# A change to a kernel

A Trainium2 kernel in raw Bass. Each change is traced through the code before it is run; then its result is given, and at the end why.

## The inputs

From the reference program:

~~~python
D_MODEL = 1024
BATCH = 1
SEQ = 1024
DEPTH = 1
DEC_BATCH = 8
DEC_SEQ = 8
PAST_LEN = 2048
PAGE_SIZE = 128
N_HEADS = 8
N_KV_HEADS = 2
REP = N_HEADS // N_KV_HEADS
HEAD_DIM = 64
ATTN_WIDTH = N_HEADS * HEAD_DIM
KV_WIDTH = N_KV_HEADS * HEAD_DIM
WINDOW = 128
ATTN_BLOCK = WINDOW
ROT_DIM = HEAD_DIM // 4
ROPE_THETA = 500000.0
NEG_INF = -1e30
SSM_WIDTH = D_MODEL - ATTN_WIDTH
SSM_GROUP = 16
N_SSM_GROUPS = SSM_WIDTH // SSM_GROUP
SSM_STATE = 64
IN_WIDTH = ATTN_WIDTH + 2 * KV_WIDTH + SSM_WIDTH
PEER_HEADS = 8
N_KEYS = 128
N_EXPERTS = N_KEYS * N_KEYS
PEER_TOPK = 16
PEER_QDIM = 256
PEER_HALF = PEER_QDIM // 2
PEER_CHUNK = 128
RMS_EPS = 1e-5
kernel_name = 'hymba_swa_s5_peer_step'
~~~

The reference program's inputs, by name, type and shape:

~~~text
x_prompt: float32 [1, 1024, 1024]
x_sample: float32 [8, 8, 1024]
cache_k: float32 [1, 8, 128, 2, 64]
cache_v: float32 [1, 8, 128, 2, 64]
state_ssm_re: float32 [1, 8, 32, 64]
state_ssm_im: float32 [1, 8, 32, 64]
norm_mix: float32 [1, 1024]
w_in: float32 [1, 1024, 1280]
b_in: float32 [1, 1280]
attn_sinks: float32 [1, 8]
ssm_lam_re: float32 [1, 32, 64]
ssm_lam_im: float32 [1, 32, 64]
ssm_log_step: float32 [1, 32]
ssm_b_re: float32 [1, 32, 64, 16]
ssm_b_im: float32 [1, 32, 64, 16]
ssm_c_re: float32 [1, 32, 16, 64]
ssm_c_im: float32 [1, 32, 16, 64]
ssm_d: float32 [1, 512]
ssm_w_glu: float32 [1, 512, 512]
ssm_b_glu: float32 [1, 512]
norm_attn_out: float32 [1, 512]
norm_ssm_out: float32 [1, 512]
w_out: float32 [1, 1024, 1024]
norm_ffn: float32 [1, 1024]
peer_w_query: float32 [1, 1024, 2048]
peer_sub_keys: float32 [1, 8, 2, 128, 128]
peer_u: float32 [1, 16384, 1024]
peer_v: float32 [1, 16384, 1024]
norm_final: float32 [1024]
~~~

## The kernel

This version passes the check below. Parts that the changes do not touch are left out, as marked.

~~~python
from contextlib import ExitStack
import concourse.bass as bass
import numpy as np
from concourse import mybir
F32 = mybir.dt.float32
U32 = mybir.dt.uint32
ALU = mybir.AluOpType
ACT = mybir.ActivationFunctionType
AX = mybir.AxisListType
P = 128
D = 1024
KD = D // P
SEQ, NB, DEC = 1024, 8, 8
NS_ROWS = NB * DEC
PT = SEQ // P
ROWS_PAD = (PT + 1) * P
assert 2 * NS_ROWS == P
PAST = 2048
HEADS, KV, REP, HD = 8, 2, 4, 64
AW = HEADS * HD
W = 128
ROT = HD // 4
HALF = ROT // 2
SW = D - AW
# ... lines 25 to 30 left out
IN_W = AW + 2 * KV * HD + SW
U_COL = AW + 2 * KV * HD
# ... lines 33 to 35 left out
SCALE = HD ** -0.5
# ... lines 37 to 41 left out
class Count:
    def __init__(self, sem, step=1):
        self.sem, self.step = sem, step
        self.first = 2 if step == 1 else 1
    def prime(self, eng):
        assert self.step == 1
        eng.sem_inc(self.sem, 1)
    def mark(self, ins):
        ins.then_inc(self.sem, 16 if self.step >= 16 else 1)
    def of(self, eng, t):
        if isinstance(t, int) and t + self.first <= 0:
            return
        eng.wait_ge(self.sem, (t + self.first) * self.step)
    def held(self, eng, t):
        self.of(eng, t)
        eng.nop(nofuse=True)
class Steps:
    def __init__(self, sem):
        self.sem, self.n = sem, 0
    def mark(self, ins):
        self.n += 1
        ins.then_inc(self.sem, 1)
        return self.n
    def chain(self, eng, ins):
        self.mark(ins)
        eng.wait_ge(self.sem, self.n)
class Core:
    def __init__(self, nc, ctx, sems):
        self.nc, self.ctx, self.sems = nc, ctx, sems
    def sb(self, name, shape, dt=F32):
        return self.ctx.enter_context(self.nc.sbuf_tensor(name, shape, dt))
    def ps(self, name, shape):
        return self.ctx.enter_context(self.nc.psum_tensor(name, shape, F32))
    def sem(self, name):
        self.sems.append(self.nc.alloc_semaphore(name=name))
        return self.sems[-1]
    def count(self, name, step=1):
        return Count(self.sem(name), step)
    def steps(self, name):
        return Steps(self.sem(name))
def bcast(ap, n, dim):
    shape = list(ap.shape)
    return ap.unsqueeze(dim).to_broadcast(shape[:dim] + [n] + shape[dim:])
def mix_tokens(nc, sems, a, s, shared):
    with ExitStack() as ctx:
        c = Core(nc, ctx, sems)
        w_in = c.sb("w_in", [P, KD, IN_W])
        w_top, g_attn, ident, half = shared.w_top, shared.g_attn, shared.ident, shared.half
        b_in = c.sb("b_in", [P, IN_W])
# ... lines 91 to 96 stand in the diff
        xT = c.sb("xT", [P, KD, P])
        pj = c.sb("pj", [P, 2, IN_W])
        rt = c.sb("rt", [P, 4, HEADS + KV, HALF])
        qT = c.sb("qT", [P, REP, P])
        kT = c.sb("kT", [P, 2, P])
        vb = c.sb("vb", [P, 2, P])
        sc = c.sb("sc", [P, HEADS, 2 * W])
        pr = c.sb("pr", [P, HEADS, 2 * W])
        ptr = c.sb("ptr", [P, 2 * HEADS, P])
        at = c.sb("at", [P, AW])
        at2 = c.sb("at2", [P, AW])
        aT = c.sb("aT", [P, AW // P, P])
        small = c.sb("small_a", [P, 8, HEADS])
        stat = c.sb("stat_a", [P, 8])
        mx, nm, sd, es, rs, den, rden = (small[:, i, :] for i in range(7))
        ssx, msx, rsx, ssa, msa, rsa = (stat[:, i:i + 1] for i in range(6))
        PJ = c.ps("PJ", [P, 3, 512])
        SC = c.ps("SC", [P, 4, 2, 2 * W])
# ... lines 115 to 124 stand in the diff
                 "qkT_done scored maxed shifted probs_done p_turned ptr_act ptr_dve weighed at_done "
# ... lines 126 to 170 stand in the diff
                    k[n].prime(pool)
                def rstd(t, src, ms, out, width, ready, mid, done):
                    ready.held(pool, t)
# ... lines 174 to 184 stand in the diff
                    pool.tensor_tensor(rt[:, 1], x2, sin, ALU.mult)
                    pool.tensor_tensor(rt[:, 2], x2, cos, ALU.mult)
                    k["rope_mul"].mark(pool.tensor_tensor(rt[:, 3], x1, sin, ALU.mult))
# ... lines 188 to 222 stand in the diff
                    for h in range(HEADS):
# ... lines 224 to 247 stand in the diff
                        ins = nc.vector.tensor_tensor(
# ... lines 249 to 283 stand in the diff
                    k["at_done"].mark(nc.vector.tensor_tensor(
                        at[:].rearrange("p (h d) -> p h d", d=HD), X[:].rearrange("p (h d) -> p h d", d=HD),
                        bcast(rden, HD, 2), ALU.mult))
                    k["at_done"].of(dve, t)
# ... lines 288 to 328 stand in the diff
                    for r in range(REP):
# ... lines 330 to 335 stand in the diff
                        ins = nc.tensor.matmul(SC[:, h // 2, h % 2, :], qT[g * HD:(g + 1) * HD, r, :],
# ... lines 337 to 342 stand in the diff
                    for h in range(HEADS):
                        for w in range(2):
                            n = 2 * h + w
                            ins = nc.tensor.transpose(SCf[:, n * P:(n + 1) * P], pr[:, h, w * W:(w + 1) * W], ident[:])
                    k["p_turned"].mark(ins)
                    k["ptr_act"].of(pe, t)
                    k["ptr_dve"].of(pe, t)
                    k["v_kept"].of(pe, t)
                    k["aT_done"].of(pe, t - 1)
                    for h in range(HEADS):
                        g = h // REP
                        for w in range(2):
# ... lines 355 to 376 stand in the diff
    def __getitem__(self, name):
        if name not in self.sems:
            self.sems[name] = self.core.sem(f"{self.phase}_{name}")
        return self.sems[name]
def mix_samples(nc, sems, a, s, shared):
    with ExitStack() as ctx:
        c = Core(nc, ctx, sems)
        w_top, g_attn, ident, half = shared.w_top, shared.g_attn, shared.ident, shared.half
        R, NK = NS_ROWS, W + DEC
        qkv = c.sb("qkv_s", [R, U_COL])
        xr = c.sb("xr_s", [R, D])
# ... lines 388 to 390 left out
        mask = c.sb("mask_s", [P, NK])
        sink = c.sb("sink_s", [P, KV])
        qT = c.sb("qT_s", [P, NB, REP, DEC])
        kT = c.sb("kT_s", [P, NB, NK])
        sc = c.sb("sc_s", [P, 4, NK])
# ... lines 396 to 401 left out
        at = c.sb("at_s", [R, AW])
        at2 = c.sb("at2_s", [R, AW])
        aT = c.sb("aT_s", [P, AW // P, R])
        mx, nm, sd, es, rs, den, rden = (small[:, i, :] for i in range(7))
        ss, ms, rstd = (stat[0:R, i:i + 1] for i in range(3))
# ... lines 407 to 411 left out
        loads, qkv_in, back_in, stores = c.sem("loads_s"), c.sem("qkv_in"), c.sem("back_in"), c.sem("stores_s")
        with nc.Block() as block:
            @block.sync
            def _(sp):
                sp.dma_start(qkv[:], s["pj"]).then_inc(qkv_in, 16)
                sp.dma_start(kc[:], a["cache_k"].rearrange("b j n -> j b n")).then_inc(loads, 16)
                sp.dma_start(vc[:], a["cache_v"].rearrange("b j n -> j b n")).then_inc(loads, 16)
# ... lines 419 to 425 stand in the diff
                    sp.dma_start(out[:, W - DEC:W, :], s["pj"][:, lo:lo + KV * HD].rearrange("(b i) n -> b i n", i=DEC)).then_inc(stores, 16)
                sp.wait_ge(ev["o_done"], 1)
                sp.dma_start(s["attn_s"], oS[:].rearrange("p n d -> p (n d)")).then_inc(ev["o_out"], 16)
                sp.wait_ge(ev["o_out"], 16)
# ... lines 430 to 434 left out
                sp.wait_ge(ev["x1"], 1)
                for lo in (SEQ, SEQ + R):
                    sp.dma_start(s["x1"][lo:lo + R, :], xr[:]).then_inc(stores, 16)
                sp.wait_ge(stores, 16 * 6)
            @block.gpsimd
            def _(pool):
                pool.wait_ge(ev["ss"], 1)
                pool.tensor_scalar(ms, ss, 1.0 / AW, EPS, ALU.mult, ALU.add).then_inc(ev["ms"], 1)
                pool.wait_ge(ev["ms"], 1)
                pool.tensor_tensor(rstd, ms, half[0:R, :], ALU.pow).then_inc(ev["rstd"], 1)
            @block.scalar
            def _(act):
# ... lines 447 to 450 left out
                act.wait_ge(ev["shifted"], 1)
                for n in range(4):
                    nc.scalar.activation(pr[:, n, :], sc[:, n, :], ACT.Exp, bias=nm[:, n:n + 1], accum_out=rs[:, n:n + 1])
                nc.scalar.activation(es, sd, ACT.Exp).then_inc(ev["probs"], 1)
                act.wait_ge(ev["p_turned"], 1)
# ... lines 456 to 460 left out
            def _(dve):
                dve.wait_ge(ev["k_turned"], 1)
                nc.vector.tensor_copy(kT[:, :, 0:W], KB[:]).then_inc(ev["kT"], 1)
                dve.wait_ge(loads, 16 * 6)
                dve.wait_ge(ev["scored"], 1)
# ... lines 466 to 471 left out
                ins.then_inc(ev["maxed"], 1)
                dve.wait_ge(ev["maxed"], 1)
                nc.vector.tensor_scalar(nm, mx, -1.0, None, ALU.mult)
                nc.vector.tensor_tensor(sd.rearrange("p (g f) -> p g f", g=KV), bcast(sink[:], 2, 2),
                                        mx.rearrange("p (g f) -> p g f", g=KV), ALU.subtract).then_inc(ev["shifted"], 1)
                dve.wait_ge(ev["probs"], 1)
                nc.vector.tensor_tensor(den, rs, es, ALU.add).then_inc(ev["den"], 1)
                dve.wait_ge(ev["den"], 1)
                nc.vector.reciprocal(rden, den).then_inc(ev["rden"], 1)
                dve.wait_ge(ev["rden"], 1)
                dve.wait_ge(ev["weighed"], 1)
                nc.vector.tensor_tensor(oS[:], PO[:, 0, 0:4 * HD].rearrange("p (n d) -> p n d", d=HD),
                                        bcast(rden, HD, 2), ALU.mult).then_inc(ev["o_done"], 1)
                dve.wait_ge(back_in, 16 * NB * KV)
                nc.vector.tensor_tensor_reduce(at2[:], at[:], at[:], 1.0, 0.0, ALU.mult, ALU.add, ss).then_inc(ev["ss"], 1)
                dve.wait_ge(ev["ss"], 1)
                dve.wait_ge(ev["rstd"], 1)
                nc.vector.tensor_scalar(at2[:], at[:], rstd, None, ALU.mult).then_inc(ev["at2"], 1)
                dve.wait_ge(ev["a_turned"], 1)
                nc.vector.tensor_tensor(aT[:], TR[:, 0:4 * R].rearrange("p (k n) -> p k n", n=R), bcast(g_attn[:], R, 2),
                                        ALU.mult).then_inc(ev["aT"], 1)
                dve.wait_ge(ev["mixed"], 1)
# ... lines 494 to 496 left out
                ins.then_inc(ev["x1"], 1)
            @block.tensor
            def _(pe):
# ... lines 500 to 503 left out
                pe.wait_ge(loads, 16 * 6)
# ... lines 505 to 515 left out
                ins.then_inc(ev["scored"], 1)
# ... lines 517 to 521 left out
                ins.then_inc(ev["p_turned"], 1)
# ... lines 523 to 531 left out
                ins.then_inc(ev["weighed"], 1)
                pe.wait_ge(ev["at2"], 1)
                for j in range(AW // P):
                    ins = nc.tensor.transpose(TR[:, j * R:(j + 1) * R], at2[:, j * P:(j + 1) * P], ident[0:R, 0:R])
                ins.then_inc(ev["a_turned"], 1)
                pe.wait_ge(ev["aT"], 1)
# ... lines 538 to 541 left out
                ins.then_inc(ev["mixed"], 1)
class Shared:
    def __init__(self, c):
        self.w_top = c.sb("w_top", [P, AW // P, D])
        self.g_attn = c.sb("g_attn", [P, AW // P])
        self.ident = c.sb("ident", [P, P])
        self.half = c.sb("minus_half", [P, 1])
def run_ssm(nc, sems, a, s):
    with ExitStack() as ctx:
        c = Core(nc, ctx, sems)
        ident = c.sb("ident_c", [P, P])
# ... lines 553 to 583 left out
        loads, u_in, us_in, toe, stores = (c.sem(n) for n in ("loads_m", "u_in", "us_in", "toe_in", "stores_m"))
        copied = c.sem("bu_copied")
        y_copied = c.sem("y_copied")
        def tell(eng, name):
            eng.sem_inc(ev[name], 1)
        def mul(eng, st, dst, x, y, t1, t2, part, neg=False):
# ... lines 590 to 609 left out
        with nc.Block() as block:
            @block.sync
            def _(sp):
                sp.dma_start(lstep[:], a["log_step"]).then_inc(loads, 16)
                for x, part in enumerate(("re", "im")):
                    sp.dma_start(lam[x][:], a[f"lam_{part}"]).then_inc(loads, 16)
                    sp.dma_start(Bm[x][:], a[f"b_{part}"]).then_inc(loads, 16)
                    sp.dma_start(Cm[x][:], a[f"c_{part}"]).then_inc(loads, 16)
                    sp.dma_start(h0[x][:], a[f"h0_{part}"]).then_inc(loads, 16)
                sp.dma_start(dsk[:].rearrange("p g c -> p (g c)"), a["d_skip"].to_broadcast([CH, SW])).then_inc(loads, 16)
                sp.dma_start(ident[:], a["ident"]).then_inc(loads, 16)
                sp.dma_start(U2[:], s["u"][0:SEQ, :].rearrange("(c j) n -> c (j n)", j=L)).then_inc(u_in, 16)
# ... lines 622 to 635 left out
                sp.dma_start(s["y_ssm"][0:SEQ, :].rearrange("(c j) n -> c (j n)", j=L), U2[:]).then_inc(stores, 16)
# ... lines 637 to 659 left out
            def _(act):
                def f(dst, src, func, **kw):
                    ac.chain(act, nc.scalar.activation(dst, src, func, **kw))
                act.wait_ge(loads, 16 * 11)
# ... lines 664 to 676 left out
                for b in range(8):
                    act.wait_ge(ev["u_turned"], b + 1)
                    nc.scalar.activation(XT[:, 4 * b:4 * b + 4, 0:CK], PA[:, b, :].rearrange("p (g n) -> p g n", n=CK),
                                         ACT.Copy).then_inc(ev["xt"], 1)
                act.wait_ge(ev["us_turned"], 1)
                nc.scalar.activation(XT[:, :, CK:NC], PA[:, 0, 0:GRP * NB].rearrange("p (g n) -> p g n", n=NB),
                                     ACT.Copy).then_inc(ev["xt"], 1)
# ... lines 684 to 712 left out
            def _(dve):
                tt, ts = nc.vector.tensor_tensor, nc.vector.tensor_scalar
                def link(ins):
                    dv.chain(dve, ins)
                dve.wait_ge(loads, 16 * 11)
# ... lines 718 to 774 left out
                nc.vector.scalar_tensor_tensor(WC[1][:].rearrange("p q m -> p (q m)"), T1[:], -1.0, T2[:],
                                               ALU.mult, ALU.subtract).then_inc(ev["wc"], 1)
# ... lines 777 to 782 left out
                tt(K16[:, :, 0:CH], K16[:, :, 0:CH], dd[:], ALU.add).then_inc(ev["k16"], 1)
# ... lines 784 to 814 left out
            def _(pe):
                pe.wait_ge(loads, 16 * 11)
# ... lines 817 to 822 left out
                pe.wait_ge(ev["xt"], 1)
# ... lines 824 to 827 left out
                pe.wait_ge(ev["xt"], 9)
# ... lines 829 to 873 left out
class PerTile:
    def __init__(self, sem, per):
        self.sem, self.n, self.base, self.per = sem, 0, 0, per
    def chain(self, eng, t, ins, nop=False):
        self.n += 1
        ins.then_inc(self.sem, 1)
        eng.wait_ge(self.sem, self.n if t is None else self.base + t * self.per + self.n)
# ... lines 881 to 887 left out
def retrieve_experts(nc, sems, a, s):
    with ExitStack() as ctx:
        c = Core(nc, ctx, sems)
        KS, NSLOT, UR, VR, DG = TOPK, EH * TOPK, 8, 4, 4
# ... lines 892 to 898 left out
        w_bot = c.sb("w_bot", [P, SW // P, D])
        w_glu = c.sb("w_glu", [P, SW // P, SW])
        b_glu = c.sb("b_glu", [P, SW])
        g_ffn = c.sb("g_ffn", [P, D])
        g_fin = c.sb("g_fin", [P, D])
        g_ssm = c.sb("g_ssm", [P, SW // P])
        ident = c.sb("ident_d", [P, P])
# ... lines 906 to 909 left out
        xr = c.sb("xr", [P, D])
# ... lines 911 to 915 left out
        S = c.sb("S", [P, EH, KEYS])
# ... lines 917 to 943 left out
        squares = S[:].rearrange("p h n -> p (h n)")
        (ss_y, ms_y, sd_y, rs_y, ss_x, ms_x, sd_x, rs_x, ss_o, ms_o, sd_o, rs_o) = (stat[:, i:i + 1] for i in range(12))
        ACC = c.ps("ACC", [P, 2, 512])
        TQ = c.ps("TQ", [P, 2, 512])
        ZS = c.ps("ZS", [P, 2, 512])
# ... lines 949 to 955 stand in the diff
            "y_gelu y_turned yT_done z_done zb_done gate_y sd_y_done yn_done yn_turned ynT_done bot_done xr_done "
            "sd_x_done xn_done xn_turned xnT_done q_a q_b q_c q_d qT_a qT_b qT_c qT_d s_a s_b S_a S_b topped_a topped_b "
            "idx_ready nmax_done ex_done gate_ready idx_taken first_taken last_taken xn_taken gate_taken acc_begun acc_taken "
            "ss_o_done ms_y_done ms_x_done ms_o_done sd_o_done out_ready out_stored").split()}
        u_in = [c.sem(f"u_in{i}") for i in range(UR)]
        v_in = [c.sem(f"v_in{i}") for i in range(VR)]
        dots = c.sem("dots_done")
        pv = c.sem("v_used")
        gelus, wgts, diags = c.sem("gelus"), c.sem("weights_done"), c.sem("diags_done")
        dch = PerTile(c.sem("dve_steps_e"), DVE_STEPS)
        def ring_in(eng, sems, t, s_):
            n = len(sems)
            eng.wait_ge(sems[s_ % n], t * (16 * NSLOT // n) + 16 * (s_ // n + 1))
# ... lines 969 to 973 left out
        with nc.Block() as block:
            @block.sync
            def _(sp):
                def load_y(t):
                    k["yn_turned"].held(sp, t - 1)
                    y_in.mark(sp.dma_start(y[:], s["y_ssm"][bass.ts(t, P), :]))
                def load_xr(t):
                    k["acc_begun"].held(sp, t - 1)
                    xr_in.mark(sp.dma_start(xr[:], s["x1"][bass.ts(t, P), :]))
                def out(t, n):
                    k["out_ready"].held(sp, t)
                    dst = a["y"][bass.ts(t, P), :] if n == P else a["y"][SEQ:SEQ + n, :]
# ... lines 986 to 988 left out
                    sp.sem_inc(k["out_stored"].sem, 1)
                k["out_stored"].prime(sp)
                load_y(0)
                load_xr(0)
                sp.dma_start(ident[:], a["ident"]).then_inc(early, 16)
# ... lines 994 to 1002 stand in the diff
                sp.dma_start(wq[:], a["w_query"].rearrange("(k p) n -> p k n", p=P)).then_inc(weights, 16)
                load_y(1)
                with sp.Fori(0, PT - 1) as t:
# ... lines 1006 to 1008 left out
                load_xr(PT)
                out(PT - 1, P)
                out(PT, NS_ROWS)
            @block.gpsimd
            def _(pool):
                def gather(ring, table, which, col, sems, s_):
                    pool.indirect_dma_start(
                        out=ring[:, s_ % len(sems), :], out_offset=None, in_=a[table],
                        in_offset=bass.IndirectOffsetOnAxis(ap=which[:, col:col + 1], axis=0)
# ... lines 1018 to 1046 left out
            def _(act):
# ... lines 1048 to 1128 left out
                act.wait_ge(early, 64)
# ... lines 1130 to 1142 left out
            def _(dve):
# ... lines 1144 to 1162 left out
                def prepare(t, h, j):
# ... lines 1164 to 1193 left out
                    elif h in (4, 5) and j % 2 == 1:
# ... lines 1195 to 1199 left out
                        if i == 7:
                            dve.sem_inc(k[f"topped_{n}"].sem, 1)
# ... lines 1202 to 1240 left out
                def product(t, h, j):
# ... lines 1242 to 1246 left out
                    V.tensor_tensor_reduce(row, row, xn[:], 1.0, 0.0, ALU.mult, ALU.add, dot[:, s_:s_ + 1]).then_inc(dots, 1)
# ... lines 1248 to 1265 left out
                def retrieve(turn, t):
# ... lines 1267 to 1282 left out
                    n, slots = (NS_ROWS, NSLOT // 2) if turn == "samples" else (P, NSLOT)
                    sum_out(t, n, t * NSLOT + slots)
                    norm_out(t, n)
                for n in ("zb_done yn_done ynT_done xr_done xn_done topped_a topped_b first_taken last_taken idx_taken idx_ready nmax_done gate_ready "
                          "acc_taken ss_o_done ms_y_done ms_x_done ms_o_done out_ready").split():
# ... lines 1288 to 1296 stand in the diff
                for j in range(KS):
                    product(0, 0, j)
                    prepare(1, 0, j)
                dch.loop_begins()
                with dve.Fori(0, PT - 1) as t:
                    retrieve("steady", t)
                dch.turn_ends()
                retrieve("eighth", PT - 1)
                dch.turn_ends()
                retrieve("samples", PT)
            @block.tensor
            def _(pe):
                def prepare(t, h, j):
                    at = (h, j)
                    if at == (0, 4):
                        k["y_gelu"].of(pe, t)
                        k["xnT_done"].of(pe, t - 1)
                        for n in range(SW // P):
                            ins = nc.tensor.transpose(TQ[:, 0, n * P:(n + 1) * P], y[:, n * P:(n + 1) * P], ident[:])
                        k["y_turned"].mark(ins)
                    elif at == (0, 9):
# ... lines 1318 to 1364 left out
                def begin(t):
                    k["xr_done"].of(pe, t)
                    k["acc_taken"].of(pe, t - 1)
                    for b in range(2):
                        ins = nc.tensor.matmul(ACC[:, b, :], ident[:], xr[:, 512 * b:512 * b + 512],
                                               start=True, stop=False)
                    k["acc_begun"].mark(ins)
                def add_v(t, s_, last):
                    pe.wait_ge(diags, t * NSLOT + s_ + 1)
                    ring_in(pe, v_in, t, s_)
                    for b in range(2):
                        ins = nc.tensor.matmul(ACC[:, b, :], dg[:, s_ % DG, :], v_ring[:, s_ % VR, 512 * b:512 * b + 512],
                                               start=False, stop=last)
                    ins.then_inc(pv, 1)
                def retrieve(turn, t):
                    begin(t)
                    last = (NSLOT // 2 if turn == "samples" else NSLOT) - 1
                    for h, u, prep in blocks(turn, t):
                        for j in range(KS):
                            s_ = KS * (h - 1) + j
                            add_v(t, s_, s_ == last)
                            if prep:
                                prepare(*prep, j)
                for n in ("y_turned z_done yn_turned bot_done xn_turned q_a q_b q_c q_d s_a s_b acc_begun").split():
# ... lines 1389 to 1397 stand in the diff
                with pe.Fori(0, PT - 1) as t:
                    retrieve("steady", t)
                retrieve("eighth", PT - 1)
                retrieve("samples", PT)
# ... lines 1402 to 1415 left out
def host_layout(x):
    f = {n: np.ascontiguousarray(np.asarray(v)) for n, v in x.items()}
    rows = np.zeros((ROWS_PAD, D), np.float32)
    rows[:SEQ] = f["x_prompt"].reshape(SEQ, D)
# ... lines 1420 to 1422 left out
    pos[SEQ:SEQ + NS_ROWS] = np.tile(PAST + np.arange(DEC), NB)
    inv = np.float32(500000.0) ** (-np.arange(HALF, dtype=np.float32) * np.float32(2.0) / np.float32(ROT))
    ang = pos[:, None] * inv[None, :].astype(np.float32)
    rope = np.concatenate([np.cos(ang), np.sin(ang)], axis=1).astype(np.float32)
    q, key = np.arange(P)[:, None], np.arange(W)[None, :]
    off = np.float32(NEG / SCALE)
    mask = np.zeros((ROWS_PAD, 2 * W), np.float32)
    for t in range(PT):
        own = np.where(key <= q, 0, off)
        before = np.where((key > q) & (t > 0), 0, off)
# ... lines 1433 to 1439 left out
    out = {
        "x": rows, "rope": rope, "mask": mask, "mask_s": mask_s,
        "ident": np.eye(P, dtype=np.float32), "fold": np.tile(np.eye(P // 2, P, dtype=np.float32), (2, 1)),
# ... lines 1443 to 1447 left out
        "g_ffn": f["norm_ffn"].reshape(1, D), "g_final": f["norm_final"].reshape(1, D),
        "sink": f["attn_sinks"].reshape(1, HEADS),
        "sink_s": np.ascontiguousarray(np.broadcast_to(
            f["attn_sinks"].reshape(KV, 1, REP, 1), (KV, 4, REP, DEC)).reshape(KV, P).T),
        "w_out": f["w_out"][0], "w_glu": f["ssm_w_glu"][0], "b_glu": f["ssm_b_glu"].reshape(1, SW),
# ... lines 1453 to 1458 left out
        "d_skip": f["ssm_d"].reshape(1, SW),
# ... lines 1460 to 1465 left out
OUTPUTS = {
    "y": (SEQ + NS_ROWS, D), "new_k_prompt": (W, KV * HD), "new_v_prompt": (W, KV * HD),
    "ssm_re_prompt": (P, PAIRS), "ssm_im_prompt": (P, PAIRS),
    "new_k_sample": (NB, W, KV * HD), "new_v_sample": (NB, W, KV * HD),
# ... lines 1470 to 1476 stand in the diff
    import concourse.bacc as bacc
    from concourse.bass_utils import run_bass_kernel_spmd
    nc = bacc.Bacc("TRN2", target_bir_lowering=False, num_devices=1)
    laid = host_layout(inputs)
# ... lines 1481 to 1495 left out
    return (got["y"][:SEQ].reshape(1, SEQ, D), got["y"][SEQ:].reshape(NB, DEC, D),
# ... lines 1497 to 1500 left out
~~~

## The check

Each version is built for the chip and then run in the instruction-level simulator with its race detector on. The run must end, and the outputs must be finite and agree with the reference within bounds. A version can fail by a data race, a semaphore race, a deadlock, NaN or inf, wrong values, a read of memory that it has not written, or a refusal by the build. The simulator fills memory that was never written with NaN and refuses most reads of bytes that still belong to an earlier tile.

## Change 1, to the kernel above

~~~diff
--- before.py
+++ after.py
@@ -91,6 +91,7 @@
         g_mix = c.sb("g_mix", [P, KD])
         sink = c.sb("sink", [P, HEADS])
         xt = c.sb("xt", [P, 2, D])
+        xk = c.sb("xk", [P, 2, D])
         rope = c.sb("rope", [P, 2, 2 * HALF])
         mask = c.sb("mask", [P, 2, 2 * W])
         xs = c.sb("xs", [P, D])
@@ -115,10 +116,10 @@
         X = c.ps("X", [P, 512])
         QK = SC[:, 2:4, :, :].rearrange("p b c n -> p (b c n)")
         SCf = SC[:, :, :, :].rearrange("p b c n -> p (b c n)")
-        weights = c.sem("weights_in")
+        weights, w_in_in, late = c.sem("weights_in"), c.sem("w_in_in"), c.sem("late_in")
         kept = c.sem("kv_out")
         zeroed = c.sem("zeroed_a")
-        tile_in = c.count("tile_in", 48)
+        x_in, tables_in, xk_in = c.count("x_in", 16), c.count("tables_in", 32), c.count("xk_in", 16)
         u_out = c.count("u_out", 16)
         x1_out = c.count("x1_out", 16)
         names = ("ssx_done rsx_done xs_done x_turned xT_done projected pj_done roped v_kept qk_turned "
@@ -126,45 +127,66 @@
                  "ssa_done rsa_done at2_done a_turned aT_done mixed x1_done msx_done msa_done rope_mul "
                  "den_done rden_done").split()
         k = {n: c.count(n) for n in names}
-        N_W = 8
-        def load(eng, t, p):
-            tile_in.mark(eng.dma_start(xt[:, p, :], a["x"][bass.ts(t, P), :]))
-            tile_in.mark(eng.dma_start(rope[:, p, :], a["rope"][bass.ts(t, P), :]))
-            tile_in.mark(eng.dma_start(mask[:, p, :], a["mask"][bass.ts(t, P), :]))
+        N_W = 4
+        W_COLS = ((0, 512), (512, U_COL), (U_COL, IN_W))
+        def steps(eng, step):
+            step(0, 0, first=True)
+            with eng.Fori(0, PT // 2 - 1) as i:
+                step(i * 2 + 1, 1)
+                step(i * 2 + 2, 0)
+            step(PT - 1, 1, last=True)
         with nc.Block() as block:
             @block.sync
             def _(sp):
-                def prologue():
-                    load(sp, 0, 0)
-                    sp.dma_start(w_in[:], a["w_in"].rearrange("(k p) n -> p k n", p=P)).then_inc(weights, 16)
-                    sp.dma_start(b_in[:], a["b_in"].to_broadcast([P, IN_W])).then_inc(weights, 16)
-                    sp.dma_start(g_mix[:], a["g_mix"]).then_inc(weights, 16)
-                    sp.dma_start(g_attn[:], a["g_attn"]).then_inc(weights, 16)
-                    sp.dma_start(sink[:], a["sink"].to_broadcast([P, HEADS])).then_inc(weights, 16)
-                    sp.dma_start(ident[:], a["ident"]).then_inc(weights, 16)
-                    sp.dma_start(w_top[:], a["w_out"][0:AW, :].rearrange("(k p) n -> p k n", p=P)).then_inc(weights, 16)
-                    sp.dma_start(half[:], a["minus_half"]).then_inc(weights, 16)
-                def step(t, p):
-                    load(sp, t + 1, 1 - p)
-                    k["pj_done"].held(sp, t + 1)
-                    u_out.mark(sp.dma_start(s["u"][bass.ts(t + 1, P), :], pj[:, 1 - p, U_COL:]))
+                def load_x(t, p):
+                    k["xs_done"].held(sp, t - 2)
+                    x_in.mark(sp.dma_start(xt[:, p, :], a["x"][bass.ts(t, P), :]))
+                def load_tables(t, p):
+                    k["maxed"].held(sp, t - 2)
+                    tables_in.mark(sp.dma_start(rope[:, p, :], a["rope"][bass.ts(t, P), :]))
+                    tables_in.mark(sp.dma_start(mask[:, p, :], a["mask"][bass.ts(t, P), :]))
+                def load_residual(t, p):
+                    xk_in.mark(sp.dma_start(xk[:, p, :], a["x"][bass.ts(t, P), :]))
+                def store_x1(t, p):
                     k["x1_done"].held(sp, t)
-                    x1_out.mark(sp.dma_start(s["x1"][bass.ts(t, P), :], xt[:, p, :]))
-                    u_out.held(sp, t + 1)
-                    x1_out.held(sp, t)
-                prologue()
-                k["pj_done"].held(sp, 0)
-                u_out.mark(sp.dma_start(s["u"][0:P, :], pj[:, 0, U_COL:]))
-                u_out.held(sp, 0)
-                with sp.Fori(0, PT // 2) as i:
-                    for p in range(2):
-                        step(i * 2 + p, p)
+                    x1_out.mark(sp.dma_start(s["x1"][bass.ts(t, P), :], xk[:, p, :]))
+                def store_u(t, p):
+                    k["pj_done"].held(sp, t)
+                    u_out.mark(sp.dma_start(s["u"][bass.ts(t, P), :], pj[:, p, U_COL:]))
+                def step(t, p, first=False, last=False):
+                    if not last:
+                        load_x(t + 2, p)
+                    load_tables(t + 1, 1 - p)
+                    if not first:
+                        store_x1(t - 1, 1 - p)
+                        x1_out.held(sp, t - 1)
+                    if not last:
+                        load_residual(t + 1, 1 - p)
+                    store_u(t + 1, 1 - p)
+                load_x(0, 0)
+                load_x(1, 1)
+                sp.dma_start(ident[:], a["ident"]).then_inc(weights, 16)
+                sp.dma_start(g_mix[:], a["g_mix"]).then_inc(weights, 16)
+                sp.dma_start(half[:], a["minus_half"]).then_inc(weights, 16)
+                sp.dma_start(b_in[:], a["b_in"].to_broadcast([P, IN_W])).then_inc(weights, 16)
+                w_rows = a["w_in"].rearrange("(k p) n -> p k n", p=P)
+                for lo, hi in W_COLS:
+                    sp.dma_start(w_in[:, :, lo:hi], w_rows[:, :, lo:hi]).then_inc(w_in_in, 16)
+                load_tables(0, 0)
+                sp.dma_start(sink[:], a["sink"].to_broadcast([P, HEADS])).then_inc(late, 16)
+                sp.dma_start(g_attn[:], a["g_attn"]).then_inc(late, 16)
+                sp.dma_start(w_top[:], a["w_out"][0:AW, :].rearrange("(k p) n -> p k n", p=P)).then_inc(late, 16)
+                load_residual(0, 0)
+                store_u(0, 0)
+                steps(sp, step)
                 k["roped"].held(sp, PT)
                 sp.dma_start(a["new_k_prompt"], pj[:, 1, AW:AW + KV * HD]).then_inc(kept, 16)
                 sp.dma_start(a["new_v_prompt"], pj[:, 1, AW + KV * HD:U_COL]).then_inc(kept, 16)
                 sp.dma_start(s["pj"], pj[0:NS_ROWS, 0, 0:U_COL]).then_inc(kept, 16)
-                sp.dma_start(s["x_s"], xt[0:NS_ROWS, 0, :]).then_inc(kept, 16)
-                sp.wait_ge(kept, 16 * 4)
+                store_x1(PT - 1, 1)
+                sp.wait_ge(kept, 16 * 3)
+                x1_out.held(sp, PT - 1)
+                u_out.held(sp, PT)
             @block.gpsimd
             def _(pool):
                 for n in ("roped", "rsx_done", "msx_done", "v_kept", "rsa_done", "msa_done", "rope_mul"):
@@ -174,11 +196,17 @@
                     mid.mark(pool.tensor_scalar(ms, src, 1.0 / width, EPS, ALU.mult, ALU.add))
                     mid.held(pool, t)
                     done.mark(pool.tensor_tensor(out, ms, half[:], ALU.pow))
+                def rstd_x(t):
+                    k["xs_done"].held(pool, t - 1)
+                    rstd(t, ssx, msx, rsx, D, k["ssx_done"], k["msx_done"], k["rsx_done"])
+                def rstd_a(t):
+                    rstd(t, ssa, msa, rsa, AW, k["ssa_done"], k["msa_done"], k["rsa_done"])
                 def rotate(t, p):
                     heads = pj[:, p, 0:AW + KV * HD].rearrange("p (h d) -> p h d", d=HD)
                     x1, x2 = heads[:, :, 0:HALF], heads[:, :, HALF:ROT]
                     cos = bcast(rope[:, p, 0:HALF], HEADS + KV, 1)
                     sin = bcast(rope[:, p, HALF:], HEADS + KV, 1)
+                    tables_in.held(pool, t)
                     k["pj_done"].held(pool, t)
                     k["roped"].held(pool, t - 1)
                     pool.tensor_tensor(rt[:, 0], x1, cos, ALU.mult)
@@ -188,35 +216,38 @@
                     k["rope_mul"].held(pool, t)
                     pool.tensor_tensor(x1, rt[:, 0], rt[:, 1], ALU.subtract)
                     k["roped"].mark(pool.tensor_tensor(x2, rt[:, 2], rt[:, 3], ALU.add))
-                def step(t, p):
+                def step(t, p, first=False, last=False):
+                    if not first:
+                        rstd_a(t - 1)
                     k["weighed"].held(pool, t - 1)
                     k["v_kept"].mark(pool.tensor_copy(vb[:, p, :], pj[:, p, AW + KV * HD:U_COL]))
-                    rstd(t + 1, ssx, msx, rsx, D, k["ssx_done"], k["msx_done"], k["rsx_done"])
+                    if not last:
+                        rstd_x(t + 2)
                     rotate(t + 1, 1 - p)
-                    rstd(t, ssa, msa, rsa, AW, k["ssa_done"], k["msa_done"], k["rsa_done"])
                 pool.memset(kT[:, 1, :], 0.0).then_inc(zeroed, 1)
                 pool.memset(vb[:, 1, :], 0.0).then_inc(zeroed, 1)
                 pool.wait_ge(weights, 16 * N_W)
-                rstd(0, ssx, msx, rsx, D, k["ssx_done"], k["msx_done"], k["rsx_done"])
+                rstd_x(0)
+                rstd_x(1)
                 rotate(0, 0)
-                with pool.Fori(0, PT // 2) as i:
-                    for p in range(2):
-                        step(i * 2 + p, p)
+                steps(pool, step)
+                rstd_a(PT - 1)
             @block.scalar
             def _(act):
                 for n in ("ssx_done", "qkT_done", "probs_done", "ptr_act"):
                     k[n].prime(act)
                 def squares(t, p):
-                    tile_in.of(act, t)
+                    x_in.of(act, t)
                     k["x_turned"].of(act, t - 1)
+                    k["msx_done"].of(act, t - 1)
                     k["ssx_done"].mark(nc.scalar.activation(xs[:], xt[:, p, :], ACT.Square, accum_out=ssx))
-                def step(t, p):
+                def step(t, p, first=False, last=False):
                     k["qk_turned"].of(act, t)
                     k["scored"].of(act, t - 1)
-                    act.wait_ge(zeroed, 2)
+                    if first:
+                        act.wait_ge(zeroed, 2)
                     nc.scalar.activation(qT[:].rearrange("p r n -> p (r n)"), QK[:, 0:512], ACT.Copy)
                     k["qkT_done"].mark(nc.scalar.activation(kT[:, p, :], QK[:, 512:512 + P], ACT.Copy))
-                    squares(t + 1, 1 - p)
                     k["shifted"].of(act, t)
                     k["p_turned"].of(act, t - 1)
                     k["den_done"].of(act, t - 1)
@@ -224,24 +255,27 @@
                         nc.scalar.activation(pr[:, h, :], sc[:, h, :], ACT.Exp, bias=nm[:, h:h + 1],
                                              accum_out=rs[:, h:h + 1])
                     k["probs_done"].mark(nc.scalar.activation(es, sd, ACT.Exp))
+                    if not last:
+                        squares(t + 2, p)
                     k["p_turned"].of(act, t)
                     k["weighed"].of(act, t - 1)
                     nc.scalar.activation(ptr[:, 0:4, :].rearrange("p a n -> p (a n)"), SCf[:, 0:512], ACT.Copy)
                     k["ptr_act"].mark(nc.scalar.activation(
                         ptr[:, 4:8, :].rearrange("p a n -> p (a n)"), SCf[:, 512:1024], ACT.Copy))
                 squares(0, 0)
-                with act.Fori(0, PT // 2) as i:
-                    for p in range(2):
-                        step(i * 2 + p, p)
+                squares(1, 1)
+                steps(act, step)
             @block.vector
             def _(dve):
                 for n in ("xs_done", "xT_done", "pj_done", "maxed", "shifted", "ptr_dve", "at_done", "ssa_done",
                           "at2_done", "aT_done", "x1_done", "den_done", "rden_done"):
                     k[n].prime(dve)
-                def project(t, p):
+                def normalise(t, p):
                     k["rsx_done"].of(dve, t)
                     k["ssx_done"].of(dve, t)
+                    x_in.of(dve, t)
                     k["xs_done"].mark(nc.vector.tensor_scalar(xs[:], xt[:, p, :], rsx, None, ALU.mult))
+                def take_columns(t):
                     k["x_turned"].of(dve, t)
                     k["projected"].of(dve, t - 1)
                     for b in range(2):
@@ -249,35 +283,14 @@
                             xT[:, 4 * b:4 * b + 4, :], PJ[:, b, :].rearrange("p (k n) -> p k n", n=P),
                             bcast(g_mix[:, 4 * b:4 * b + 4], P, 2), ALU.mult)
                     k["xT_done"].mark(ins)
+                def take_projection(t, p):
                     k["projected"].of(dve, t)
-                    tile_in.of(dve, t)
+                    u_out.of(dve, t - 2)
                     k["v_kept"].of(dve, t - 2)
-                    for b, (lo, hi) in enumerate(((0, 512), (512, U_COL), (U_COL, IN_W))):
+                    for b, (lo, hi) in enumerate(W_COLS):
                         ins = nc.vector.tensor_tensor(pj[:, p, lo:hi], PJ[:, b, 0:hi - lo], b_in[:, lo:hi], ALU.add)
                     k["pj_done"].mark(ins)
-                def step(t, p):
-                    k["scored"].of(dve, t)
-                    k["probs_done"].of(dve, t - 1)
-                    tile_in.held(dve, t)
-                    for h in range(HEADS):
-                        ins = nc.vector.tensor_tensor_reduce(
-                            sc[:, h, :], SC[:, h // 2, h % 2, :], mask[:, p, :], SCALE, sink[:, h:h + 1],
-                            ALU.add, ALU.max, mx[:, h:h + 1])
-                    k["maxed"].mark(ins)
-                    k["maxed"].of(dve, t)
-                    nc.vector.tensor_scalar(nm, mx, -1.0, None, ALU.mult)
-                    k["shifted"].mark(nc.vector.tensor_tensor(sd, sink[:], mx, ALU.subtract))
-                    project(t + 1, 1 - p)
-                    k["probs_done"].of(dve, t)
-                    k["at_done"].of(dve, t - 1)
-                    k["den_done"].mark(nc.vector.tensor_tensor(den, rs, es, ALU.add))
-                    k["den_done"].of(dve, t)
-                    k["rden_done"].mark(nc.vector.reciprocal(rden, den))
-                    k["p_turned"].of(dve, t)
-                    k["weighed"].of(dve, t - 1)
-                    nc.vector.tensor_copy(ptr[:, 8:12, :].rearrange("p a n -> p (a n)"), SCf[:, 1024:1536])
-                    k["ptr_dve"].mark(nc.vector.tensor_copy(
-                        ptr[:, 12:16, :].rearrange("p a n -> p (a n)"), SCf[:, 1536:2048]))
+                def divide(t):
                     k["weighed"].of(dve, t)
                     k["rden_done"].of(dve, t)
                     k["at2_done"].of(dve, t - 1)
@@ -288,41 +301,101 @@
                     k["a_turned"].of(dve, t - 1)
                     k["ssa_done"].mark(nc.vector.tensor_tensor_reduce(at2[:], at[:], at[:], 1.0, 0.0,
                                                                       ALU.mult, ALU.add, ssa))
+                def normalise_out(t):
                     k["ssa_done"].of(dve, t)
                     k["rsa_done"].of(dve, t)
                     k["at2_done"].mark(nc.vector.tensor_scalar(at2[:], at[:], rsa, None, ALU.mult))
+                def take_out_columns(t):
                     k["a_turned"].of(dve, t)
+                    k["mixed"].of(dve, t - 1)
                     k["aT_done"].mark(nc.vector.tensor_tensor(
                         aT[:], X[:].rearrange("p (k n) -> p k n", n=P), bcast(g_attn[:], P, 2), ALU.mult))
+                def add_residual(t, p):
                     k["mixed"].of(dve, t)
+                    xk_in.of(dve, t)
                     for b in range(2):
-                        half_row = xt[:, p, 512 * b:512 * b + 512]
+                        half_row = xk[:, p, 512 * b:512 * b + 512]
                         ins = nc.vector.tensor_tensor(half_row, PJ[:, b, :], half_row, ALU.add)
                     k["x1_done"].mark(ins)
+                def step(t, p, first=False, last=False):
+                    if not first:
+                        divide(t - 1)
+                    normalise(t + 1, 1 - p)
+                    if not first:
+                        normalise_out(t - 1)
+                    take_columns(t + 1)
+                    if not first:
+                        take_out_columns(t - 1)
+                    k["scored"].of(dve, t)
+                    k["probs_done"].of(dve, t - 1)
+                    tables_in.held(dve, t)
+                    for h in range(HEADS):
+                        ins = nc.vector.tensor_tensor_reduce(
+                            sc[:, h, :], SC[:, h // 2, h % 2, :], mask[:, p, :], SCALE, sink[:, h:h + 1],
+                            ALU.add, ALU.max, mx[:, h:h + 1])
+                    k["maxed"].mark(ins)
+                    k["maxed"].of(dve, t)
+                    nc.vector.tensor_scalar(nm, mx, -1.0, None, ALU.mult)
+                    k["shifted"].mark(nc.vector.tensor_tensor(sd, sink[:], mx, ALU.subtract))
+                    if not first:
+                        add_residual(t - 1, 1 - p)
+                    k["probs_done"].of(dve, t)
+                    k["at_done"].of(dve, t - 1)
+                    k["den_done"].mark(nc.vector.tensor_tensor(den, rs, es, ALU.add))
+                    k["den_done"].of(dve, t)
+                    k["rden_done"].mark(nc.vector.reciprocal(rden, den))
+                    take_projection(t + 1, 1 - p)
+                    k["p_turned"].of(dve, t)
+                    k["weighed"].of(dve, t - 1)
+                    nc.vector.tensor_copy(ptr[:, 8:12, :].rearrange("p a n -> p (a n)"), SCf[:, 1024:1536])
+                    k["ptr_dve"].mark(nc.vector.tensor_copy(
+                        ptr[:, 12:16, :].rearrange("p a n -> p (a n)"), SCf[:, 1536:2048]))
                 dve.wait_ge(weights, 16 * N_W)
-                project(0, 0)
-                with dve.Fori(0, PT // 2) as i:
-                    for p in range(2):
-                        step(i * 2 + p, p)
+                normalise(0, 0)
+                take_columns(0)
+                take_projection(0, 0)
+                dve.wait_ge(late, 16 * 3)
+                steps(dve, step)
+                divide(PT - 1)
+                normalise_out(PT - 1)
+                take_out_columns(PT - 1)
+                add_residual(PT - 1, 1)
             @block.tensor
             def _(pe):
                 for n in ("x_turned", "projected", "qk_turned", "scored", "p_turned", "weighed", "a_turned", "mixed"):
                     k[n].prime(pe)
-                def project(t):
+                def turn_x(t):
                     k["xs_done"].of(pe, t)
-                    k["x1_done"].of(pe, t - 2)
                     k["pj_done"].of(pe, t - 1)
                     for j in range(KD):
                         ins = nc.tensor.transpose(PJ[:, j // 4, (j % 4) * P:(j % 4 + 1) * P],
                                                   xs[:, j * P:(j + 1) * P], ident[:])
                     k["x_turned"].mark(ins)
+                def project(t):
                     k["xT_done"].of(pe, t)
-                    for b, (lo, hi) in enumerate(((0, 512), (512, U_COL), (U_COL, IN_W))):
+                    for b in (2, 0, 1):
+                        lo, hi = W_COLS[b]
+                        if isinstance(t, int) and t == 0:
+                            pe.wait_ge(w_in_in, 16 * 3)
+                        if b == 0:
+                            k["x1_done"].of(pe, t - 2)
                         for j in range(KD):
                             ins = nc.tensor.matmul(PJ[:, b, 0:hi - lo], xT[:, j, :], w_in[:, j, lo:hi],
                                                    start=(j == 0), stop=(j == KD - 1))
                     k["projected"].mark(ins)
-                def step(t, p):
+                def turn_out(t):
+                    k["at2_done"].of(pe, t)
+                    for j in range(AW // P):
+                        ins = nc.tensor.transpose(X[:, j * P:(j + 1) * P], at2[:, j * P:(j + 1) * P], ident[:])
+                    k["a_turned"].mark(ins)
+                def mix(t):
+                    k["aT_done"].of(pe, t)
+                    for b in range(2):
+                        for j in range(AW // P):
+                            ins = nc.tensor.matmul(PJ[:, b, :], aT[:, j, :], w_top[:, j, 512 * b:512 * b + 512],
+                                                   start=(j == 0), stop=(j == AW // P - 1))
+                    k["mixed"].mark(ins)
+                def step(t, p, first=False, last=False):
                     k["roped"].of(pe, t)
                     k["ptr_act"].of(pe, t - 1)
                     k["ptr_dve"].of(pe, t - 1)
@@ -330,6 +403,9 @@
                         nc.tensor.transpose(QK[:, r * P:(r + 1) * P], pj[:, p, r * P:(r + 1) * P], ident[:])
                     k["qk_turned"].mark(nc.tensor.transpose(
                         QK[:, 512:512 + P], pj[:, p, AW:AW + KV * HD], ident[:]))
+                    turn_x(t + 1)
+                    if not first:
+                        turn_out(t - 1)
                     k["qkT_done"].of(pe, t)
                     for h in range(HEADS):
                         g, r = divmod(h, REP)
@@ -337,6 +413,9 @@
                                                kT[g * HD:(g + 1) * HD, :, :].rearrange("p a n -> p (a n)"),
                                                start=True, stop=True)
                     k["scored"].mark(ins)
+                    if not first:
+                        k["xT_done"].of(pe, t + 1)
+                        mix(t - 1)
                     project(t + 1)
                     k["probs_done"].of(pe, t)
                     k["maxed"].of(pe, t)
@@ -355,22 +434,14 @@
                             ins = nc.tensor.matmul(X[:, h * HD:(h + 1) * HD], ptr[:, 2 * h + w, :],
                                                    vb[:, w, g * HD:(g + 1) * HD], start=(w == 0), stop=(w == 1))
                     k["weighed"].mark(ins)
-                    k["at2_done"].of(pe, t)
-                    for j in range(AW // P):
-                        ins = nc.tensor.transpose(X[:, j * P:(j + 1) * P], at2[:, j * P:(j + 1) * P], ident[:])
-                    k["a_turned"].mark(ins)
-                    k["aT_done"].of(pe, t)
-                    k["pj_done"].of(pe, t + 1)
-                    for b in range(2):
-                        for j in range(AW // P):
-                            ins = nc.tensor.matmul(PJ[:, b, :], aT[:, j, :], w_top[:, j, 512 * b:512 * b + 512],
-                                                   start=(j == 0), stop=(j == AW // P - 1))
-                    k["mixed"].mark(ins)
                 pe.wait_ge(weights, 16 * N_W)
+                turn_x(0)
                 project(0)
-                with pe.Fori(0, PT // 2) as i:
-                    for p in range(2):
-                        step(i * 2 + p, p)
+                pe.wait_ge(late, 16 * 3)
+                steps(pe, step)
+                turn_out(PT - 1)
+                k["pj_done"].of(pe, PT)
+                mix(PT - 1)
 class Once:
     def __init__(self, core, phase):
         self.core, self.phase, self.sems = core, phase, {}
@@ -419,7 +490,7 @@
                 sp.dma_start(vn[:], s["pj"][:, AW + KV * HD:U_COL].rearrange("(b i) n -> i b n", i=DEC)).then_inc(loads, 16)
                 sp.dma_start(mask[:], a["mask_s"]).then_inc(loads, 16)
                 sp.dma_start(sink[:], a["sink_s"]).then_inc(loads, 16)
-                sp.dma_start(xr[:], s["x_s"]).then_inc(loads, 16)
+                sp.dma_start(xr[:], a["x"][SEQ:SEQ + R, :]).then_inc(loads, 16)
                 for n, lo in (("k", AW), ("v", AW + KV * HD)):
                     out = a[f"new_{n}_sample"]
                     sp.dma_start(out[:, 0:W - DEC, :], a[f"cache_{n}"][:, DEC:W, :]).then_inc(stores, 16)
@@ -949,7 +1020,7 @@
         OP = c.ps("OP", [P, 2, 512])
         acc = ACC[:].rearrange("p b n -> p (b n)")
         weights = c.sem("weights_e")
-        early = c.sem("weights_e1")
+        early, bottom = c.sem("weights_e1"), c.sem("weights_e2")
         y_in, xr_in = c.count("y_in", 16), c.count("xr_in", 16)
         stored = c.sem("stored_e")
         k = {n: c.count(n) for n in (
@@ -994,9 +1065,9 @@
                 sp.dma_start(w_glu[:], a["w_glu"].rearrange("(k p) n -> p k n", p=P)).then_inc(early, 16)
                 sp.dma_start(b_glu[:], a["b_glu"].to_broadcast([P, SW])).then_inc(early, 16)
                 sp.dma_start(g_ssm[:], a["g_ssm"]).then_inc(early, 16)
-                sp.dma_start(w_bot[:], a["w_out"][AW:D, :].rearrange("(k p) n -> p k n", p=P)).then_inc(weights, 16)
+                sp.dma_start(w_bot[:], a["w_out"][AW:D, :].rearrange("(k p) n -> p k n", p=P)).then_inc(bottom, 16)
+                sp.dma_start(g_ffn[:], a["g_ffn"].to_broadcast([P, D])).then_inc(bottom, 16)
                 sp.dma_start(fold[:], a["fold"]).then_inc(weights, 16)
-                sp.dma_start(g_ffn[:], a["g_ffn"].to_broadcast([P, D])).then_inc(weights, 16)
                 sp.dma_start(g_fin[:], a["g_final"].to_broadcast([P, D])).then_inc(weights, 16)
                 sp.dma_start(place[:], a["place"].to_broadcast([P, NCAND])).then_inc(weights, 16)
                 sp.dma_start(keys[:].rearrange("d c n -> d (c n)"), a["keys"]).then_inc(weights, 16)
@@ -1288,9 +1359,12 @@
                     k[n].prime(dve)
                 dve.sem_inc(dots, UR)
                 dve.wait_ge(early, 64)
-                dve.wait_ge(weights, 16 * 7)
                 for h in range(EH):
                     for j in range(KS):
+                        if (h, j) == (2, 0):
+                            dve.wait_ge(bottom, 16 * 2)
+                        elif (h, j) == (3, 0):
+                            dve.wait_ge(weights, 16 * 5)
                         prepare(0, h, j)
                 take_first(0, False)
                 take_rest(0, False)
@@ -1389,9 +1463,12 @@
                     k[n].prime(pe)
                 pe.sem_inc(pv, VR)
                 pe.wait_ge(early, 64)
-                pe.wait_ge(weights, 16 * 7)
                 for h in range(EH):
                     for j in range(KS):
+                        if (h, j) == (2, 0):
+                            pe.wait_ge(bottom, 16 * 2)
+                        elif (h, j) == (3, 0):
+                            pe.wait_ge(weights, 16 * 5)
                         prepare(0, h, j)
                 for j in range(KS):
                     prepare(1, 0, j)
@@ -1470,7 +1547,7 @@
     "ssm_re_sample": (P, PAIRS, NB), "ssm_im_sample": (P, PAIRS, NB),
 }
 SCRATCH = {
-    "u": (ROWS_PAD, SW), "x1": (ROWS_PAD, D), "pj": (NS_ROWS, U_COL), "x_s": (NS_ROWS, D),
+    "u": (ROWS_PAD, SW), "x1": (ROWS_PAD, D), "pj": (NS_ROWS, U_COL),
     "attn_s": (P, 4 * HD), "y_ssm": (ROWS_PAD, SW),
 }
 def kernel(**inputs):
~~~

### Trace

1. Hunks in order.
 - `xk` [P,2,D] is added. `tile_in` (48) becomes `x_in` (16), `tables_in` (32) and `xk_in` (16); `w_in_in` and `late` are new.
 - `steps` peels tile 0 and tile 7 and runs t = 1..6 in `Fori(0, 3)`.
 - SP gets split loads, x1 stored from `xk`, and `u_out` no longer held every step.
 - Pool gets `rstd_x` two tiles ahead and `rstd_a` one tile late. ACT squares two tiles ahead.
 - DVE and PE delay the output half of tile t-1 into step t, over PJ, X, `at2` and `aT`.
 - `mix_samples` reads `a["x"]` instead of `x_s`.
 - `retrieve_experts` splits `bottom` (2 DMAs) from `weights` (5).

2. Space and counts. `xk` adds 8192 B per partition. The large pieces are w_in 40960, w_top 16384, pj 10240, four of 8192 (xt, sc, pr, ptr), xk 8192, at/at2/aT 6144, b_in 5120, xs and xT 4096 each. The sum is near 137 KB, far below about 208 KiB. PSUM is PJ 3 + SC 4 + X 1 = 8 banks, unchanged. `weights` gets ident, g_mix, half, b_in = 4, matching `N_W = 4`. `late` gets sink, g_attn, w_top = 3. `w_in_in` gets 3 and is waited at 48.

3. Does the tile range stay covered? `load_x`: 0, 1, then t+2 for t = 0..6, so up to 8. `load_tables`: 0, then t+1 for 0..7, up to 8. `load_residual`: 0, then 1..7. `squares` and `rstd_x` reach 8. `normalise(8)` and `take_projection(8)` run in step 7. `x1` is stored for 0..6 in steps and 7 at the end. `x1_out.held(sp, 7)` is 128 = 8 stores, and `u_out.held(sp, 8)` is 144 = 9 stores. All agree.

4. Can PJ be overwritten too early? PE step t: `turn_x(t+1)` waits `pj_done(t)`; project(t) had already waited `x1_done(t-2)` before bank 0. `mix(t-1)` follows `k["xT_done"].of(pe, t + 1)`, so the turned columns have been taken. `project(t+1)` writes bank 2 first, freed by `pj_done(t)`, then waits `x1_done(t-1)` before banks 0 and 1. For the tail, `pj_done(8)` precedes `mix(7)`. This holds, banks included.

5. X, `at2`, `aT`: `turn_out(t-1)` waits `at2_done(t-1)`, which follows `divide(t-1)` reading X. Weighing t waits `aT_done(t-1)`. `aT` is rewritten only after `k["mixed"].of(dve, t - 1)`. `rden` is protected by `at_done(t-1)` before `den`. Closed.

6. `xs` and the statistics: ACT `squares(t)` waits `x_turned(t-1)` and the new `msx_done(t-1)`, so neither `xs` nor `ssx` is overwritten while read. Pool waits `xs_done(t-1)` before replacing `rsx`. `rsa` is ordered through `ssa_done(t)`, which follows `at2_done(t-1)`.

7. Deadlock, middle trip t = 3. DVE divides 2 (weighed by PE step 2), normalises 4 (rsx 4 from Pool step 2, squares 4 from ACT step 2), then takes rsa 2 from the start of Pool step 3. PE needs xs 4, at2 2, then `qkT_done(3)`, scores, mixes 2. DVE does maxed 3, adds residual 2, and PE goes on to project banks 0 and 1 of tile 4. SP stores x1(2), holds, loads residual 4, stores u(4). `take_projection(4)` asks `u_out(2)`, issued in SP step 1. No cycle. First trip: `divide` and the rest are skipped, and `squares(1)` needs only `x_turned(0)`. Last trip: the tail waits follow weighed 7. No cycle.

8. Slots: xt slot t is reloaded after `xs_done(t-2)`, which covers ACT's read through `ssx_done`. Tables follow `maxed(t-2)`, which implies rotation and scoring. pj slot: `u_out(t-2)`, `v_kept(t-2)`, and PE's turn through scored. `xk` is reloaded after `x1_out.held(sp, t - 1)`. Byte reuse is ordered if each DMA wait means its own DMA.

9. Does it? `load_x(0, 0)` holds on 0+2-2 = 0 and returns; `load_x(1, 1)` holds on `xs_done` ≥ 1, met by the prime. Both DMAs are therefore in flight, each adding 16 to `x_in`. ACT's `x_in.of(act, 0)` waits for 16. The Trainium skill's DMA page says a DMA's 16 increments come from engines that finish independently, and that with two in flight on one semaphore an early wait can pass on the later one's increments. So 16 can be reached with parts of both, or by tile 1's sixteen. Nothing between the two issues orders them, and sharing the SP queue does not order completion.

10. Did the old code have this? There, `load(sp, 1, 1)` came after `k["pj_done"].held(sp, 0)`, and `take projection` had `tile_in.of(dve, t)`, so tile 0's 48 were complete before tile 1's issue. That ordering wait is removed.

11. Other instances. `tables_in`: `store_u(0,0)` waits `pj_done(0)`, which now waits no table DMA, so `load_tables(1)` can be issued with `load_tables(0)` in flight; `tables_in.held(pool, 0)` at 32 is ambiguous. `xk_in`: residual 0 and residual 1 have no wait on each other before `xk_in.of(dve, 0)`. `u_out`: `store_u(1)` can be issued without `u_out(0)` landed, and `u_out.of(dve, 0)` can be met by both. In contrast `w_in_in`, `late`, `kept` wait for totals.

12. Samples and experts. `a["x"][SEQ:SEQ+R]` is input with 1152 rows, the right shape, and the count stays 6. In `retrieve_experts` 2 + 5 equals the former 7. The uses of `w_bot`, `g_ffn`, `wq` inside `prepare` are mostly left out; nothing is concluded from them.

13. Weighing. Banks, slots and the step order hold. The fault met first is `x_in.of(act, 0)` at 16 with `load_x(1)` unordered against it, present in the prologue. If the simulator takes same-queue DMA completions as ordered, the version would pass. The forecast is a semaphore race on `x_in`.

Verdict before the run: it fails with a semaphore race (chance of passing: 38 in 100).

### Result

The version failed with a semaphore race.

~~~text
SemaphoreRace: Activation (I-408) waits for semaphore $105 x_in >= 16, which can be met by SP (I-53) (incremented it to 16) and also by SP (I-56) (incremented it to 32): on hardware the wait may pass after either.
~~~

## Trying a fix

Step 9 found this: the wait for `x_in >= 16` is `x_in.of(act, 0)`; I-53 and I-56 are `load_x(0, 0)` and `load_x(1, 1)`. Step 11's `tables_in`, `xk_in` and `u_out` slip alike. One semaphore per slot cures all four and keeps both loads in flight.

~~~diff
--- before.py
+++ after.py
@@ -120,6 +120,8 @@
         kept = c.sem("kv_out")
         zeroed = c.sem("zeroed_a")
-        x_in, tables_in, xk_in = c.count("x_in", 16), c.count("tables_in", 32), c.count("xk_in", 16)
-        u_out = c.count("u_out", 16)
+        x_in = [c.count(f"x_in{p}", 8) for p in range(2)]
+        tables_in = [c.count(f"tables_in{p}", 16) for p in range(2)]
+        xk_in = [c.count(f"xk_in{p}", 8) for p in range(2)]
+        u_out = [c.count(f"u_out{p}", 8) for p in range(2)]
         x1_out = c.count("x1_out", 16)
         names = ("ssx_done rsx_done xs_done x_turned xT_done projected pj_done roped v_kept qk_turned "
@@ -141,11 +143,11 @@
                 def load_x(t, p):
                     k["xs_done"].held(sp, t - 2)
-                    x_in.mark(sp.dma_start(xt[:, p, :], a["x"][bass.ts(t, P), :]))
+                    sp.dma_start(xt[:, p, :], a["x"][bass.ts(t, P), :]).then_inc(x_in[p].sem, 16)
                 def load_tables(t, p):
                     k["maxed"].held(sp, t - 2)
-                    tables_in.mark(sp.dma_start(rope[:, p, :], a["rope"][bass.ts(t, P), :]))
-                    tables_in.mark(sp.dma_start(mask[:, p, :], a["mask"][bass.ts(t, P), :]))
+                    sp.dma_start(rope[:, p, :], a["rope"][bass.ts(t, P), :]).then_inc(tables_in[p].sem, 16)
+                    sp.dma_start(mask[:, p, :], a["mask"][bass.ts(t, P), :]).then_inc(tables_in[p].sem, 16)
                 def load_residual(t, p):
-                    xk_in.mark(sp.dma_start(xk[:, p, :], a["x"][bass.ts(t, P), :]))
+                    sp.dma_start(xk[:, p, :], a["x"][bass.ts(t, P), :]).then_inc(xk_in[p].sem, 16)
                 def store_x1(t, p):
                     k["x1_done"].held(sp, t)
@@ -153,5 +155,5 @@
                 def store_u(t, p):
                     k["pj_done"].held(sp, t)
-                    u_out.mark(sp.dma_start(s["u"][bass.ts(t, P), :], pj[:, p, U_COL:]))
+                    sp.dma_start(s["u"][bass.ts(t, P), :], pj[:, p, U_COL:]).then_inc(u_out[p].sem, 16)
                 def step(t, p, first=False, last=False):
                     if not last:
@@ -187,5 +189,6 @@
                 sp.wait_ge(kept, 16 * 3)
                 x1_out.held(sp, PT - 1)
-                u_out.held(sp, PT)
+                u_out[1].held(sp, PT - 1)
+                u_out[0].held(sp, PT + 1)
             @block.gpsimd
             def _(pool):
@@ -207,5 +210,5 @@
                     cos = bcast(rope[:, p, 0:HALF], HEADS + KV, 1)
                     sin = bcast(rope[:, p, HALF:], HEADS + KV, 1)
-                    tables_in.held(pool, t)
+                    tables_in[p].held(pool, t + (1 - p))
                     k["pj_done"].held(pool, t)
                     k["roped"].held(pool, t - 1)
@@ -238,5 +241,5 @@
                     k[n].prime(act)
                 def squares(t, p):
-                    x_in.of(act, t)
+                    x_in[p].of(act, t + (1 - p))
                     k["x_turned"].of(act, t - 1)
                     k["msx_done"].of(act, t - 1)
@@ -274,5 +277,5 @@
                     k["rsx_done"].of(dve, t)
                     k["ssx_done"].of(dve, t)
-                    x_in.of(dve, t)
+                    x_in[p].of(dve, t + (1 - p))
                     k["xs_done"].mark(nc.vector.tensor_scalar(xs[:], xt[:, p, :], rsx, None, ALU.mult))
                 def take_columns(t):
@@ -286,5 +289,5 @@
                 def take_projection(t, p):
                     k["projected"].of(dve, t)
-                    u_out.of(dve, t - 2)
+                    u_out[p].of(dve, t - (1 + p))
                     k["v_kept"].of(dve, t - 2)
                     for b, (lo, hi) in enumerate(W_COLS):
@@ -313,5 +316,5 @@
                 def add_residual(t, p):
                     k["mixed"].of(dve, t)
-                    xk_in.of(dve, t)
+                    xk_in[p].of(dve, t + (1 - p))
                     for b in range(2):
                         half_row = xk[:, p, 512 * b:512 * b + 512]
@@ -329,5 +332,5 @@
                     k["scored"].of(dve, t)
                     k["probs_done"].of(dve, t - 1)
-                    tables_in.held(dve, t)
+                    tables_in[p].held(dve, t + (1 - p))
                     for h in range(HEADS):
                         ins = nc.vector.tensor_tensor_reduce(
~~~

`Count` adds one, so tile t of slot p waits for (t + 2 - p) * 8, or * 16 for the two tables. A slot's next DMA follows `xs_done`, `maxed`, `x1_out` or `pj_done`, each behind the earlier wait, so no uncounted increment races. The final `u_out` holds want 64 and 80. Four more semaphores are needed. A hidden fault in left-out lines, such as weight use inside the experts' `prepare`, is the main risk; a pass is likely. Chance of passing: 83 in 100.

The patched version passed the check.

The run confirms that the patched version ends with correct outputs and no race reported; it was not run on a chip. The patch cures the fault and keeps both loads of a slot pair in flight, so it gives up no overlap. No run tested the `tables_in`, `xk_in` and `u_out` hunks alone. A trap stays: with step 8, `Count.mark` would add 1, so these DMAs must use `then_inc` with 16.

## Why change 1 failed

The rule is in the Trainium skill's DMA page: sixteen increments of one DMA come from engines that finish independently, so with two DMAs in flight on one semaphore, a wait that counts only one of them is ambiguous. An increment that a wait does not count is safe when it is ordered after the wait or after the increments that the wait counts; `load_x(1, 1)` is ordered after neither. Before the change, `tile_in.of(dve, t)` stood before `pj_done`, on which SP held before the next load, so the next load's increments came after the counted ones.

On a chip the result could be wrong: the page reports stale partitions under this pattern, and ACT could square unlanded parts of `xt`.

The trace in hindsight. The forecast of the trace was right, by the true cause. Step 9 decided it, and step 10 correctly named the lost protection; that wait stood in DVE's old `project`.

Step 7 has one false clause: "`squares(1)` needs only `x_turned(0)`". It also waits for `x_in` tile 1 and `k["msx_done"].of(act, t - 1)`; no cycle follows, since Pool's `rstd_x(0)` precedes `rstd_x(1)`.

The result settles step 13's doubt: the checker does not take these two SP loads as ordered.

Step 11's further overlaps on `tables_in`, `xk_in` and `u_out` were not reported by a run. The patched version closes them with a semaphore per slot. Step 12 left the uses inside `prepare` open because most of those lines are left out; the passing run reports no fault there.

To carry over. When a change prefetches deeper or removes a wait between DMAs, check each wait for a count on a DMA semaphore: every increment that it does not count must be ordered after the wait or after the increments that it counts. A wait for the total, as on `late`, leaves none uncounted. Where an increment is ordered after neither, add the order or give each in-flight slot its own semaphore.
